# A change to a kernel

A Trainium2 kernel in Tile. Each change is traced through the code before it is run; then its result is given, and at the end why.

## The inputs

From the reference program:

~~~python
D_MODEL = 2048
BATCH = 1
SEQ = 256
DEPTH = 1
MIX_WIDTH = D_MODEL
HEAD_DIM = 128
DSWA_HEADS = (MIX_WIDTH // 2) // HEAD_DIM
DSWA_CONFIGS = ((128, 1), (512, 4), (2048, 16))
ROT_DIM = HEAD_DIM // 4
ROPE_THETA = 500000.0
MLA_HEADS = (MIX_WIDTH // 2) // HEAD_DIM
Q_LORA_RANK = 512
KV_LORA_RANK = 512
QK_NOPE_DIM = 128
QK_ROPE_DIM = 64
V_HEAD_DIM = 128
D_FF = 4 * D_MODEL
Q_BLOCK = 128
NORM_EPS = 1e-6
NEG_INF = -1e30
A_WIDTH = DSWA_HEADS * HEAD_DIM
IN_SPLITS = (A_WIDTH, 2 * A_WIDTH, 3 * A_WIDTH,
             3 * A_WIDTH + Q_LORA_RANK,
             3 * A_WIDTH + Q_LORA_RANK + KV_LORA_RANK)
IN_COLS = 3 * A_WIDTH + Q_LORA_RANK + KV_LORA_RANK + QK_ROPE_DIM
OUT_ROWS = DSWA_HEADS * HEAD_DIM + MLA_HEADS * V_HEAD_DIM
kernel_name = "hybrid_dilated_swa_mla_sandwich"
_drawn_inputs = setup_inputs
def setup_inputs(seed: int = 0) -> dict:
    key = jax.random.key(seed)
    ks = jax.random.split(key, 16)
    f32 = jnp.float32
    def w(k, shape, fan_in):
        return jax.random.normal(k, shape, f32) * (fan_in ** -0.5)
    def gain(k, n):
        return 1.0 + 0.05 * jax.random.normal(k, (DEPTH, n), f32)
    x = jax.random.normal(ks[0], (BATCH, SEQ, D_MODEL), f32)
    offset = jax.random.randint(ks[1], (BATCH, 1), 0, 2048, dtype=jnp.int32)
    positions = offset + jnp.arange(SEQ, dtype=jnp.int32)[None, :]
    return {
        "x": x,
        "positions": positions,
        "norm_attn_pre": gain(ks[2], D_MODEL),
        "norm_attn_post": gain(ks[3], D_MODEL),
        "w_in": w(ks[4], (DEPTH, D_MODEL, IN_COLS), D_MODEL),
        "q_latent_norm": gain(ks[5], Q_LORA_RANK),
        "kv_latent_norm": gain(ks[6], KV_LORA_RANK),
        "w_uq": w(ks[7], (DEPTH, Q_LORA_RANK, MLA_HEADS * (QK_NOPE_DIM + QK_ROPE_DIM)), Q_LORA_RANK),
        "w_ukv": w(ks[8], (DEPTH, KV_LORA_RANK, MLA_HEADS * (QK_NOPE_DIM + V_HEAD_DIM)), KV_LORA_RANK),
        "w_out": w(ks[9], (DEPTH, OUT_ROWS, D_MODEL), OUT_ROWS),
        "norm_mlp_pre": gain(ks[10], D_MODEL),
        "norm_mlp_post": gain(ks[11], D_MODEL),
        "w_up": w(ks[12], (DEPTH, D_MODEL, D_FF), D_MODEL),
        "w_down": w(ks[13], (DEPTH, D_FF, D_MODEL), D_FF),
    }
def setup_inputs(seed=0):
    import zlib
    import numpy as np
    out = dict(_drawn_inputs(seed))
    spreads = {}
    factors = {}
    for name, (base, spread) in spreads.items():
        noise = np.random.default_rng([zlib.crc32(name.encode()), seed]).standard_normal(out[name].shape)
        drawn = base * np.exp(spread * noise) if base else spread * noise
        out[name] = __import__('jax').numpy.asarray(drawn.astype(out[name].dtype))
    for name, factor in factors.items():
        out[name] = (out[name] * factor).astype(out[name].dtype)
    return out
~~~

## The kernel

This version passes the check below. Parts that the changes do not touch are left out, as marked.

~~~python
import numpy as np
import concourse.bass as bass
import concourse.tile as tile
from concourse import mybir
from concourse.masks import make_identity
F32 = mybir.dt.float32
F32R = mybir.dt.float32r
I32 = mybir.dt.int32
BF16 = mybir.dt.bfloat16
AF = mybir.ActivationFunctionType
OP = mybir.AluOpType
PSUM = bass.MemoryType.PSUM
P = 128
D = 2048
S = 256
NB = S // P
KD = D // P
HA = 8
HB = 8
NOPE = 128
RB = 64
RA = 32
QR = 512
KVR = 512
FF = 4 * D
EPS = 1e-6
THETA = 500000.0
CONFIGS = ((128, 1), (512, 4), (2048, 16))
NEG = -1e30
SCALE_A = 128.0 ** -0.5
SCALE_B = float((NOPE + RB)) ** -0.5
CW = 1024
MAGIC = 1.5 * 2.0 ** 23
PI_LO = 3.1415925
# ... lines 35 to 52 left out
RAW_BUFS, W_BUFS, W_AHEAD, AHEAD_NORM = 5, 8, 6, 4
APART = (5, 7)
FINE = 6
X_PIECES = ((2, 1, 1), (3, 2, 2), (5, 4, 3), (8, 7, 3), (11, 10, 3), (14, 13, 3))
N_WARM = 8
B_ORDER = ("k0", "k1", "q0", "k2", "q1", "k3", "q2", "q3")
OUT_PIECES = ((0, 0, 512), (1, 0, 512), (2, 0, 512), (3, 0, 256), (3, 256, 256))
DA = (3.0, 0.5, 3.0, 3.0, 4.0, 3.0, 0.5)
DB = (2.5, 0.5, 2.0, 3.0, 3.0, 2.0)
D_PAIR, D_KR = 3.5, 10.0
D_X0, D_X, D_SS, D_TAB = 8.0, 3.0, 3.0, (14.0, 20.0)
D_NORM, D_HT, D_SECOND = 4.5, 1.5, 4.0
UP_STEP = 2.4
D_BACK, D_TURN, D_NEG, D_LO, D_ADD = 12.0, 8.0, 9.0, 2.0, 26.0
SUMS_AHEAD = 2
UP_PAIRS = [(), *[("ab", "ab2", "ab"), ("ab2", "ab", "ab2")] * 2, ("ab", "ab2", "ab"), ("ab2", "ab", "raw"),
            ("ab", "raw", "raw")]
def up_steps(first, *groups):
    steps = [("k", k) for k in first]
    for i, ks in enumerate(groups):
        steps += [("w", i)] + [("k", k) for k in ks]
    return steps
THREE = up_steps(range(6, 11), (11, 12), (13,), (14, 15))
UP_STEPS = [up_steps(range(16))] + [THREE] * 7
ST = 10 * 256
N_SEVEN = [sum(w == "w" for w, _ in steps) for steps in UP_STEPS]
DOWN_SEVEN = ((7, 9, 11, 13, 15, 19, 21, 23, 27, 29), range(3, 28, 2))
AWAY = range(3, 12, 2)
LATE = 10
SHARED = [k for k in DOWN_SEVEN[0] if k in DOWN_SEVEN[1]]
GT = FF // 512
DOWN_STEPS = [[s for kp in range(2 * GT)
               for s in ([("w", kp)] if kp in ws else [("k", 2 * kp), ("k", 2 * kp + 1)])] for ws in DOWN_SEVEN]
MM = 512 / 2400 + 0.0025
TR = 0.109
class Flow:
    def __init__(self):
        self.clock = 0.0
        self.chains = []
    def start(self, gen, delay=0.0):
        c = [self.clock + delay, gen]
        self.chains.append(c)
        return c
    def spend(self, us):
        self.clock += us
    def pump(self):
        while self.chains:
            c = min(self.chains, key=lambda c: c[0])
            if c[0] > self.clock:
                return
            self._step(c)
    def _step(self, c):
        try:
            c[0] = self.clock + next(c[1])
        except StopIteration:
            self.chains.remove(c)
    def until(self, reached):
        while not reached():
            c = min(self.chains, key=lambda c: c[0])
            self.clock = max(self.clock, c[0])
            self._step(c)
    def finish(self, *chains):
        self.until(lambda: not any(c in self.chains for c in chains))
class Weights:
    def __init__(self, nc, pool, split, bufs, ahead):
        self.nc, self.pool, self.split_fn = nc, pool, split
        self.bufs, self.limit, self.ahead = bufs, bufs, ahead
        self.specs, self.tiles, self.done = [], [], []
        self.first, self.after = {}, {}
    def plan(self, *spec):
        self.specs.append(spec)
        self.done.append(False)
        return len(self.specs) - 1
    def load(self, src, w, name):
        raw = self.pool.tile([P, CW], F32, tag="raw", bufs=RAW_BUFS, name=name)
        out = raw[:, :w]
        if len(src.shape) == 3:
            out = out.rearrange("p (k n) -> p k n", k=src.shape[1])
        self.nc.sync.dma_start(out=out, in_=src)
        return raw
    def emit(self, upto):
        upto = min(upto, self.done.index(False) + self.limit, len(self.specs))
        while len(self.tiles) < upto:
            i = len(self.tiles)
            spec = self.specs[i]
            make = len(spec) == 1
            for f in self.first.pop(i, ()):
                f()
            if not make:
                src, nk, n, g = (*spec, None)[:4]
                w = nk * n
                raw = self.load(src if len(src.shape) == 3 else src.rearrange("(k p) n -> p k n", p=P), w, f"raw{i}")
                for f in self.after.pop(i, ()):
                    f()
            hi = self.pool.tile([P, CW], F32R, tag="hi", bufs=self.bufs, name=f"hi{i}")
            lo = self.pool.tile([P, CW], F32R, tag="lo", bufs=self.bufs, name=f"lo{i}")
            if make:
                spec[0](hi, lo)
                self.tiles.append((hi, lo))
                continue
            def v(t):
                return t[:, :w].rearrange("p (k n) -> p k n", k=nk)
            cuts = [(o, min(o + 512, w)) for o in range(0, w, 512)] if i < FINE else [(0, w)]
            for o, e in cuts:
                self.split_fn(hi[:, o:e], lo[:, o:e], raw[:, o:e], g)
            self.tiles.append((v(hi), v(lo)))
    def get(self, i):
        self.emit(i + 1 + self.ahead)
        return self.tiles[i]
    def free(self, i):
        self.done[i] = True
class Chunk:
    def __init__(self, weights, src, c0, n, kpts, cuts=None, plan=True):
        self.n, self.cuts = n, cuts or [(0, n)]
        self.weights, self.src, self.c0, self.kpts = weights, src, c0, kpts
        self.tiles = []
        self.nk = sum(kpts)
        if plan:
            self.plan(len(kpts))
    def plan(self, n):
        for kp in self.kpts[len(self.tiles):len(self.tiles) + n]:
            k = sum(self.kpts[:len(self.tiles)])
            src = self.src[k * P:(k + kp) * P, self.c0:self.c0 + self.n]
            self.tiles.append((self.weights.plan(src, kp, self.n), k, kp))
class TwoChunk(Chunk):
    def __init__(self, weights, src, c0s):
        self.n, self.cuts, self.nk, self.tiles = 1024, [(0, 512), (512, 512)], KD, []
        two = src[:, c0s[0]:c0s[0] + 2048].rearrange("r (c n) -> r c n", c=2)[:, :, :512]
        for k in range(KD):
            rows = two[k * P:(k + 1) * P]
            if k == 0:
                self.split = [weights.plan(rows[:, c, :], 1, 512) for c in range(2)]
                self.tiles.append((self.split, k, 1))
            else:
                self.tiles.append((weights.plan(rows, 1, 1024), k, 1))
def layer(nc, tc, io):
    flow = Flow()
    def pool(name, side, **kw):
        return tc.alloc_tile_pool(name=name, bufs=1, side=side, **kw)
    con = pool("con", "left")
    spare_con = con.tile([P, 32], F32, name="spare_con")
    wp = pool("wp", "left")
    ps = tc.alloc_tile_pool(name="ps", bufs=1, space=PSUM)
    dram = tc.alloc_tile_pool(name="dram", bufs=1, space=bass.MemoryType.DRAM)
    turn = {}
    def bank(i, name):
        return ps.tile([P, 512], F32, tag=f"bank{i}", bufs=1, name=name)
    def next_bank(first, n, name):
        k = turn[first] = turn.get(first, -1) + 1
        return bank(first + k % n, name)
    def acc_bank(name):
        return next_bank(0, 4, name)
    def tp_bank(name):
        return next_bank(4, 2, name)
    def at_bank(name):
        return next_bank(6, 2, name)
    def mm(out, a, b, start, stop, cost=MM):
        nc.tensor.matmul(out, a, b, start=start, stop=stop)
        flow.spend(cost)
    def transpose(out, a):
        nc.tensor.transpose(out, a, ident)
        flow.spend(TR)
    def split(hi, lo, src, g=None):
        if g is not None:
            return split_gain(hi, lo, src, g)
        nc.scalar.activation(hi, src, AF.Copy)
        nc.vector.tensor_tensor(out=lo, in0=src, in1=hi.bitcast(F32), op=OP.subtract)
    def split_gain(hi, lo, src, g):
        nc.scalar.activation(hi, src, AF.Copy, scale=g)
        nc.vector.scalar_tensor_tensor(
            out=lo, in0=src, scalar=g, in1=hi.bitcast(F32), op0=OP.mult, op1=OP.subtract)
    def tok(t, k, b):
        return t[:, k, b * P:(b + 1) * P]
    weights = Weights(nc, wp, split, W_BUFS, W_AHEAD)
    gcol = con.tile([P, 8 + KD], F32, name="gcol")
    w_in, K2 = io["w_in"], [2] * (KD // 2)
    ch_a = {}
    for half in range(2):
        if not half:
            ch_a[0, "qk"] = TwoChunk(weights, w_in, (0, 1024))
        for i, nm in enumerate("qkv"):
            if half or nm == "v":
                ch_a[half, nm] = Chunk(weights, w_in, i * 1024 + half * 512, 512, K2)
    ch_ckv = Chunk(weights, w_in, 3 * 1024 + QR, KVR + RB, [1] * KD, [(0, 288), (288, 288)])
    ch_cq = Chunk(weights, w_in, 3 * 1024, QR, K2)
    ch_b = []
    for what in B_ORDER:
        pr = int(what[1])
        if what[0] == "k":
            ch_b.append((what, Chunk(weights, io["w_ukv"], pr * 512, 512, [2, 2])))
        else:
            ch_b.append((what, Chunk(weights, io["w_uq"], pr * 384, 384, [2, 2])))
    ch_o = [Chunk(weights, io["w_out"], n * 512, 512, K2, plan=False) for n in range(4)]
    for n, m in ((0, 6), (1, 6), (0, 2), (1, 2), (2, 8), (3, 8)):
        ch_o[n].plan(m)
    def up_weight(j, k):
        return io["w_up"][k * P:(k + 1) * P, j * CW:(j + 1) * CW]
    late = {}
    def seven(load, targets):
        st, tt, H = {}, nc.vector.tensor_tensor, 512
        def fetch():
            ab = st["ab"] = load()
            st["a"], st["b"] = [ab[:, :CW], ab[:, CW:]] if not isinstance(ab, list) else ab
        def sums():
            ab, a, b = st["ab"], st["a"], st["b"]
            t, u = st["t"], st["u"] = targets()
            if not isinstance(ab, list):
                two = [x.rearrange("p (k n) -> p k n", n=H) for x in (t, ab)]
                tt(out=two[0], in0=two[1][:, 0:2, :], in1=two[1][:, 1:4:2, :], op=OP.add)
            else:
                for x, o in ((a, 0), (b, H)):
                    tt(out=t[:, o:o + H], in0=a[:, o:o + H], in1=x[:, H:], op=OP.add)
            tt(out=u[:, :H], in0=t[:, :H], in1=b[:, H:], op=OP.add)
            tt(out=u[:, H:], in0=u[:, :H], in1=b[:, :H], op=OP.add)
        def b11(hi, lo):
            split(hi[:, :H], lo[:, :H], st["a"][:, :H])
        return (fetch, sums), [b11] + [lambda hi, lo, n=n: split(hi, lo, st[n]) for n in "but"]
    def load_two(raw, queue, src):
        queue.dma_start(out=raw.rearrange("p (k n) -> p k n", k=2), in_=src.rearrange("(k p) n -> p k n", p=P))
        return raw
    def seven_up(j, kp):
        def load():
            if UP_PAIRS[j][kp] == "raw":
                return [weights.load(up_weight(j, 2 * kp + i), CW, f"raw_w{j}_{kp}{i}") for i in range(2)]
            return load_two(late[UP_PAIRS[j][kp]], nc.gpsimd if (j, kp) > (1, 0) else nc.sync,
                            io["w_up"][2 * kp * P:(2 * kp + 2) * P, j * CW:(j + 1) * CW])
        return seven(load, lambda: [late["up"].tile([P, CW], F32, tag="T", bufs=2, name=f"{n}{j}_{kp}") for n in "tu"])
    def down_sums(c, kp):
        q = late["st"][:, 2 * CW:2 * CW + 512]
        k = 2 * (kp % 2)
        four_sums(q, uT[kp // 2][:, k:k + 2, :].rearrange("p k s -> p (k s)"))
        left[c, kp] = q
    def down_parts(c, kp):
        st = dpl["dp"].tile([P, CW], F32R, tag="s", bufs=2, name=f"s{c}_{kp}")
        return st, [[st[:, w * 512 + i * P:w * 512 + (i + 1) * P] for w in range(2)] for i in range(4)]
    def down_split(c, kp):
        q = left[c, kp]
        st, left[c, kp] = down_parts(c, kp)
        split(st[:, :512], st[:, 512:], q)
        skeep[kp] = st
    def down_back(c, kp):
        st, left[c, kp] = down_parts(c, kp)
        nc.gpsimd.dma_start(out=st.bitcast(F32), in_=skeep[kp])
    def plan_seven(fetch_sums, fs, after, more=(), late_sums=0, last=()):
        at = max(len(weights.specs) - SUMS_AHEAD, after)
        fetch, sums = fetch_sums
        for n, f in (*more, (0, fetch), (-late_sums, sums), *((0, f) for f in last)):
            weights.first.setdefault(at - n, []).append(f)
        return [weights.plan(f) for f in fs], len(weights.specs)
    wide_u, after = [], 0
    for j in range(FF // CW):
        wide_u.append([])
        for what, k in UP_STEPS[j]:
            if what == "k":
                ts = [weights.plan(up_weight(j, k), 1, CW, *([gcol[:, 8 + k:9 + k]] if j < 2 or k >= 2 * max(N_SEVEN) else []))]
            else:
                ts, after = plan_seven(*seven_up(j, k), after, (), SUMS_AHEAD + 1 if not k and N_SEVEN[j - 1] else 0)
            wide_u[j].append((what, k, ts))
    def down_weight(c, k):
        return io["w_down"][k * P:(k + 1) * P, c * CW:(c + 1) * CW]
    def seven_down(c, kp):
        def load():
            n = DOWN_SEVEN[c].index(kp)
            raw = dpl["ab"]
            if n % 2:
                raw = late["u01" if c else "c"]
            return load_two(raw, nc.gpsimd if c or n > 1 else nc.sync, io["w_down"][2 * kp * P:(2 * kp + 2) * P, c * CW:(c + 1) * CW])
        return seven(load, lambda: [late["st"][:, i * CW:(i + 1) * CW] for i in range(2)])
    dpl, left, skeep, wide_d = {}, {}, {}, []
    for c in range(2):
        wide_d.append([])
        for what, k in DOWN_STEPS[c]:
            if what == "k":
                ts = [weights.plan(down_weight(c, k), 1, CW)]
            else:
                q, parts_q, back = [lambda c=c, k=k, f=f: f(c, k) for f in (down_sums, down_split, down_back)]
                more = {"last": (back,)} if c and k in SHARED else {"more": ((2, q), (1, parts_q))}
                ts, after = plan_seven(*seven_down(c, k), after, **more)
            wide_d[c].append((what, k, ts))
    def in_order(n, apart=(0, 0)):
        f, l = apart[0], n - apart[1]
        return ([(t, b) for b in range(NB) for t in range(f)] + [(t, b) for t in range(f, l) for b in range(NB)]
                + [(t, b) for b in range(NB) for t in range(l, n)])
    def proj(aT, chs, name, order=None, need=None, bank_of=None):
        accs = [[[(bank_of or acc_bank)(f"acc_{name}_{c}_{b}_{i}") for i in range(len(ch.cuts))] for b in range(NB)]
                for c, ch in enumerate(chs)]
        order = order or [(0, t, b) for t, b in in_order(len(chs[0].tiles))]
        left = {(c, b): len(ch.tiles) for c, ch in enumerate(chs) for b in range(NB)}
        uses = {}
        for c, t, b in order:
            ch = chs[c]
            i, k0, kp = ch.tiles[t]
            ws = [weights.get(x) for x in (i if isinstance(i, list) else [i])]
            i = i if isinstance(i, list) else [i]
            if need:
                need(k0 + kp - 1, b)
            if i[0] < FINE:
                hl = [(0, 0), (1, 0)], [(0, 1)]
            else:
                hl = [(0, 0), (0, 1), (1, 0)],
            for g, passes in enumerate(hl):
                for kk in range(kp):
                    k = k0 + kk
                    for j, (o, m) in enumerate(ch.cuts):
                        wt, o = (ws[j], 0) if len(ws) > 1 else (ws[0], o)
                        for p, (x, w) in enumerate(passes):
                            mm(accs[c][b][j][:, :m], tok(aT[x], k, b), wt[w][:, kk, o:o + m],
                               k == 0 and g == 0 and p == 0,
                               k == ch.nk - 1 and g == len(hl) - 1 and p == len(passes) - 1, MM * m / 512)
                    flow.pump()
            left[c, b] -= 1
            for x in i:
                uses[x] = uses.get(x, 0) + 1
                if uses[x] == NB:
                    weights.free(x)
            if not left[c, b]:
                yield c, b, accs[c][b]
    def rstd_of(ss, n, width, name, by=None):
        t = con.tile([P, n], F32, tag="rs_t", bufs=2, name=f"t_{name}")
        r = con.tile([P, n], F32, name=f"rstd_{name}")
        s, e = by or (1.0 / width, EPS)
        nc.vector.tensor_scalar(t, ss, s, e, op0=OP.mult, op1=OP.add)
        nc.gpsimd.tensor_tensor(out=r, in0=t, in1=neg_half.to_broadcast([P, n]), op=OP.pow)
        return r
    mix = pool("mix", "right")
    pa = pool("pa", "right")
    mixT = [mix.tile([P, HA + HB, S], F32R, name=f"mixT_{w}") for w in ("hi", "lo")]
    mix.tile([P, 64], F32, name="mix_pad")
    xT = [pa.tile([P, KD, S], F32R, name=f"xT_{w}") for w in ("hi", "lo")]
    pa.tile([P, 104], F32, name="pa_pad")
    neg_half = con.tile([P, 1], F32, name="neg_half")
    nc.gpsimd.memset(neg_half, -0.5)
    ident = con.tile([P, P], F32, name="ident")
    make_identity(nc, ident)
    warm = con.tile([P, 1], F32, name="warm")
    if N_WARM:
        zero = mix.tile([P, 512], BF16, name="zero")
        nc.vector.memset(zero, 0.0)
        wb = tp_bank("warm")
        for _ in range(N_WARM):
            nc.tensor.matmul(wb, zero[:, :P], zero, start=True, stop=True)
    def x_load(k0, nk):
        raw = wp.tile([P, CW], F32, tag="raw", bufs=RAW_BUFS, name=f"xraw{k0}")
        v = raw[:, :nk * (S + 1)].rearrange("p (k s) -> p k s", k=nk)
        nc.sync.dma_start(out=v, in_=io["xt"][k0 * P:(k0 + nk) * P, :].rearrange("(k p) s -> p k s", p=P))
        return v
    def x_piece(k0, nk):
        v = x_load(k0, nk)
        for kk in range(nk):
            k = k0 + kk
            split_gain(xT[0][:, k, :], xT[1][:, k, :], v[:, kk, :S], v[:, kk, S:S + 1])
    for i, k0, nk in X_PIECES:
        weights.first[i] = [lambda k0=k0, nk=nk: x_piece(k0, nk)]
    nc.scalar.activation(warm, neg_half, AF.Copy)
    x0 = x_load(0, 1)[:, 0]
    def x_first():
        nc.vector.tensor_scalar_mul(xT[0][:, 0, :], x0[:, :S], x0[:, S:])
        nc.vector.scalar_tensor_tensor(out=xT[1][:, 0, :], in0=x0[:, :S], scalar=x0[:, S:],
                                       in1=xT[0][:, 0, :].bitcast(F32), op0=OP.mult, op1=OP.subtract)
    weights.after[0] = [x_first]
    weights.emit(2)
    xs = [mix.tile([P, D], F32, name=f"x{b}") for b in range(NB)]
    cst = mix.tile([P, 704], F32, name="cst")
    freq, bias_a, bias_b = cst[:, 0:192], cst[:, 192:448], cst[:, 448:704]
    pos_i = con.tile([P, NB], I32, name="pos_i")
    trig = mix.tile([P, 2, NB, 96], F32, name="trig")
    ss0 = con.tile([P, NB], F32, name="ss0")
    ss0h = con.tile([P, NB, 2], F32, name="ss0h")
    rstd0 = []
    def prelude():
        yield D_X0
        nc.scalar.dma_start(out=gcol, in_=io["gains"])
        for pc in range(4):
            for b in range(NB):
                c = slice(pc * 512, (pc + 1) * 512)
                nc.sync.dma_start(out=xs[b][:, c], in_=io["x"][b * P:(b + 1) * P, c])
                yield D_X
        yield D_SS
        for b in range(NB):
            for pc in range(2):
                c = slice(pc * 1024, (pc + 1) * 1024)
                junk = pa.tile([P, 1024], BF16, tag="v", name=f"junk0_{b}{pc}")
                nc.scalar.activation(junk, xs[b][:, c], AF.Square, accum_out=ss0h[:, b, pc:pc + 1])
                yield 1.5
        nc.vector.reduce_sum(ss0, ss0h, axis=mybir.AxisListType.X)
        rstd0.append(rstd_of(ss0, NB, D, "pre"))
    def tables():
        yield D_TAB[0]
        nc.scalar.dma_start(out=pos_i, in_=io["pos"])
        nc.scalar.dma_start(out=cst, in_=io["consts"])
        yield D_TAB[1]
        pos_f = con.tile([P, NB], F32, name="pos_f")
        nc.vector.tensor_copy(pos_f, pos_i)
        ang = pa.tile([P, 2, NB, 96], F32, tag="qkT", bufs=2, name="ang")
        kk_ = pa.tile([P, 2, NB, 96], F32, tag="qkT", bufs=2, name="kk_")
        for w in range(2):
            for b in range(NB):
                nc.vector.tensor_scalar_mul(ang[:, w, b, :], freq[:, w * 96:(w + 1) * 96], pos_f[:, b:b + 1])
            nc.vector.tensor_scalar(kk_[:, w], ang[:, w], 1.0 / (2 * np.pi), 0.25 * w, op0=OP.mult, op1=OP.add)
        yield 1.0
        nc.vector.tensor_scalar(kk_, kk_, MAGIC, -MAGIC, op0=OP.add, op1=OP.add)
        for c in (C1, C2, C3):
            nc.vector.scalar_tensor_tensor(out=ang, in0=kk_, scalar=-c, in1=ang, op0=OP.mult, op1=OP.add)
        yield 1.0
        nc.vector.tensor_scalar_add(ang[:, 1], ang[:, 1], float(np.pi / 2))
        nc.vector.tensor_scalar(ang, ang, PI_LO, -PI_LO, op0=OP.min, op1=OP.max)
        yield 4.0
        nc.scalar.activation(trig, ang, AF.Sin)
    def rope(tmp_pool, dst, src, half, nh, first, name):
        w = 2 * half
        def table(i, lo, hi):
            return trig[:, i, :, first + lo:first + hi].unsqueeze(2).to_broadcast([P, NB, nh, hi - lo])
        t1 = tmp_pool.tile([P, NB, nh, w], F32, tag="rp1", bufs=1, name=f"rp1_{name}")
        t2 = tmp_pool.tile([P, NB, nh, w], F32, tag="rp2", bufs=1, name=f"rp2_{name}")
        nc.vector.tensor_tensor(out=t1, in0=src, in1=table(1, 0, w), op=OP.mult)
        nc.vector.tensor_tensor(out=t2[:, :, :, :half], in0=src[:, :, :, half:], in1=table(0, 0, half), op=OP.mult)
        nc.vector.tensor_tensor(out=t2[:, :, :, half:], in0=src[:, :, :, :half], in1=table(0, half, w), op=OP.mult)
        nc.vector.tensor_tensor(out=dst, in0=t1, in1=t2, op=OP.add)
    def softmax_pv(wk, dl, sc, bias, scale, v, head, name):
        s = wk.tile([P, 384], F32, tag="s", bufs=2, name=f"s_{name}")
        st = wk.tile([P, 8], F32, tag="st", bufs=3, name=f"st_{name}")
        spans = ((0, 128, bias[:, 128:256]), (128, 384, bias))
        for i, (a, e, m) in enumerate(spans):
            nc.vector.tensor_tensor_reduce(
                out=s[:, a:e], in0=sc[:, a:e], in1=m, op0=OP.add, op1=OP.max, scale=1.0,
                scalar=-3e38, accum_out=st[:, i:i + 1])
        nc.vector.tensor_scalar_mul(st[:, 2:4], st[:, 0:2], -scale)
        yield dl[2]
        for i, (a, e, m) in enumerate(spans):
            nc.scalar.activation(s[:, a:e], s[:, a:e], AF.Exp, bias=st[:, 2 + i:3 + i], scale=scale,
                                 accum_out=st[:, 4 + i:5 + i])
        yield dl[3]
        nc.vector.reciprocal(st[:, 6:8], st[:, 4:6])
        for i, (a, e, m) in enumerate(spans):
            nc.vector.tensor_scalar_mul(s[:, a:e], s[:, a:e], st[:, 6 + i:7 + i])
        yield dl[4]
        tp = tp_bank(f"pT_{name}")
        for c in range(3):
            transpose(tp[:, c * P:(c + 1) * P], s[:, c * P:(c + 1) * P])
        pT = wk.tile([P, 384], F32, tag="pT", bufs=2, name=f"pT_{name}")
        nc.scalar.activation(pT, tp[:, :384], AF.Copy)
        yield dl[5]
        o = at_bank(f"o_{name}")
        mm(o[:, :S], v[0], pT[:, :S], True, False, 2 * MM)
        mm(o[:, P:S], v[1], pT[:, S:384], False, True, MM)
        split(mixT[0][:, head, :], mixT[1][:, head, :], o[:, :S])
    def heads_a(qkv, half, hs, after):
        while any(c in flow.chains for c in after):
            yield 0.5
        for h in hs:
            nm = f"a{half}{h}"
            tp = tp_bank(f"qkT_{nm}")
            for i, w in enumerate("qk"):
                for b in range(NB):
                    transpose(tp[:, (2 * i + b) * P:(2 * i + b + 1) * P], qkv[w][:, b, h * 128:(h + 1) * 128])
            qkT = pa.tile([P, 512], F32, tag="qkT", bufs=2, name=f"qkT_{nm}")
            nc.vector.tensor_copy(qkT, tp)
            yield DA[0]
            sc = at_bank(f"sc_{nm}")
            mm(sc[:, 0:128], qkT[:, 0:128], qkT[:, 256:384], True, True, MM)
            mm(sc[:, 128:384], qkT[:, 128:256], qkT[:, 256:512], True, True, 2 * MM)
            yield DA[1]
            yield from softmax_pv(pa, DA, sc, bias_a, SCALE_A,
                                  [qkv["v"][:, b, h * 128:(h + 1) * 128] for b in range(NB)], half * 4 + h, nm)
            yield DA[6]
    def evac_a(t, accs, nm, half):
        while pre in flow.chains:
            yield 0.5
        for b in range(NB):
            nc.scalar.activation(t[:, b, :], accs[b][0], AF.Copy, scale=rstd0[0][:, b:b + 1])
        yield 1.0
        while tab in flow.chains:
            yield 0.5
        if nm != "v":
            tv = t.rearrange("p b (h d) -> p b h d", d=128)[:, :, :, :RA]
            rope(pa, tv, tv, RA // 2, 4, 0, f"{nm}{half}")
    pre = flow.start(prelude())
    tab = flow.start(tables())
    heads, evacs = [], []
    for half in range(2):
        qkv = {}
        for nms in (("qk", "v") if not half else "qkv"):
            accs = [acc for _, _, acc in proj(xT, [ch_a[half, nms]], f"{nms}{half}",
                                              bank_of=at_bank if (half, nms) == (0, "v") else None)]
            for i, nm in enumerate(nms):
                t = pa.tile([P, NB, 512], F32, tag=nm, name=f"{nm}_{half}")
                qkv[nm] = t
                evacs.append(flow.start(evac_a(t, [[acc[i]] for acc in accs], nm, half)))
            flow.pump()
        flow.finish(*heads)
        heads = [flow.start(heads_a(qkv, half, hs, evacs), 2.0 + d) for hs, d in (((0, 1), 0.0), ((2, 3), D_PAIR))]
    lat = pool("lat", "left")
    ckv = lat.tile([P, NB, KVR + RB], F32, name="ckv")
    cq = lat.tile([P, NB, QR], F32, name="cq")
    ss1 = con.tile([P, 2, NB], F32, name="ss1")
    rstd1 = {}
    latT = {"kv": [t[:, HA + 4:, :] for t in mixT]}
    def latent(c, i, n, pl):
        for b in range(NB):
            junk = pl.tile([P, 512], BF16, tag="junk", bufs=1, name=f"junk_{n}{b}")
            nc.scalar.activation(junk, c[:, b, :512], AF.Square, accum_out=ss1[:, i, b:b + 1])
        rstd1[n] = rstd_of(ss1[:, i, :], NB, 512, n)
        cT = latT[n]
        for k2 in range(2):
            t = tp_bank(f"c{n}t_{k2}")
            for kk in range(2):
                k = 2 * k2 + kk
                for b in range(NB):
                    transpose(t[:, kk * S + b * P:kk * S + (b + 1) * P], c[:, b, k * P:(k + 1) * P])
            for kk in range(2):
                k = 2 * k2 + kk
                g = (4 if n == "kv" else 0) + k
                split_gain(cT[0][:, k, :], cT[1][:, k, :], t[:, kk * S:(kk + 1) * S], gcol[:, g:g + 1])
            yield 1.0
    for _, b, acc in proj(xT, [ch_ckv], "ckv"):
        for i in range(2):
            nc.scalar.activation(ckv[:, b, i * 288:(i + 1) * 288], acc[i][:, :288], AF.Copy, scale=rstd0[0][:, b:b + 1])
    kv_chain = flow.start(latent(ckv, 0, "kv", lat), 2.0)
    for _, b, acc in proj(xT, [ch_cq], "cq"):
        nc.scalar.activation(cq[:, b, :], acc[0], AF.Copy, scale=rstd0[0][:, b:b + 1])
    flow.finish(kv_chain, *heads)
    pa.release()
    pb = pool("pb", "right")
    krT = pb.tile([P, 2, S], F32, name="krT")
    def shared_key():
        kr = pb.tile([P, NB, 2, RB], F32, name="kr")
        for j in range(2):
            rope(pb, kr[:, :, j:j + 1, :], ckv[:, :, 512:576].unsqueeze(2), RB // 2, 1, 32, f"kr{j}")
        nc.gpsimd.memset(krT, 0.0)
        yield 3.0
        t = tp_bank("krt")
        for b in range(NB):
            transpose(t[:, b * P:(b + 1) * P], kr[:, b].rearrange("p a d -> p (a d)"))
        for j in range(2):
            nc.vector.tensor_copy(krT[j * 64:(j + 1) * 64, j, :], t[j * 64:(j + 1) * 64, :S])
    latT["q"] = [pb.tile([P, 4, S], F32R, name=f"cqT_{w}") for w in ("hi", "lo")]
    pb.tile([P, 104], F32, name="pb_pad")
    q_chain = flow.start(latent(cq, 1, "q", pb), 2.0)
    kr_chain = flow.start(shared_key(), D_KR)
    kT = pb.tile([P, HB, S], F32, name="kT")
    vB = pb.tile([P, NB, HB, 128], F32, name="vB")
    def keys(pr, kb):
        t = tp_bank(f"kt{pr}")
        for h in range(2):
            for b in range(NB):
                transpose(t[:, h * S + b * P:h * S + (b + 1) * P], kb[:, b, h, :])
        nc.vector.tensor_copy(kT[:, 2 * pr:2 * pr + 2, :], t.rearrange("p (h s) -> p h s", h=2))
        yield 0
    def pair_b(pr, qb, after):
        qv = qb.rearrange("p b (h d) -> p b h d", d=192)
        qr = pb.tile([P, NB, 2, RB], F32, tag="qr", bufs=1, name=f"qr{pr}")
        rope(pb, qr, qv[:, :, :, 128:192], RB // 2, 2, 32, f"qr{pr}")
        yield 1.0
        t = tp_bank(f"qt{pr}")
        for h in range(2):
            for b in range(NB):
                transpose(t[:, h * S + b * P:h * S + (b + 1) * P], qv[:, b, h, :128])
        qT = pb.tile([P, 2, S], F32, tag="qT", bufs=2, name=f"qT{pr}")
        nc.vector.tensor_copy(qT, t.rearrange("p (h s) -> p h s", h=2))
        yield 1.5
        t = tp_bank(f"qrt{pr}")
        for b in range(NB):
            transpose(t[:, b * P:(b + 1) * P], qr[:, b].rearrange("p a d -> p (a d)"))
        qrT = pb.tile([P, S], F32, tag="qrT", bufs=2, name=f"qrT{pr}")
# ... lines 617 to 621 left out
        def head(j):
            h = 2 * pr + j
            sc = at_bank(f"sc_b{h}")
            for o, b in ((0, 0), (128, 1)):
                n = (b + 1) * P
                qs = slice(b * P, (b + 1) * P)
                mm(sc[:, o:o + n], qT[:, j, qs], kT[:, h, :n], True, False, (b + 1) * MM)
                mm(sc[:, o:o + n], qrT[:, qs], krT[:, j, :n], False, True, (b + 1) * MM)
            yield DB[1]
            yield from softmax_pv(pb, DB, sc, bias_b, SCALE_B, [vB[:, b, h, :] for b in range(NB)], HA + h, f"b{h}")
        second = flow.start(head(1), D_PAIR)
        yield from head(0)
# ... lines 634 to 636 left out
    for what, ch in ch_b:
        pr = int(what[1])
        if what[0] == "k":
            kb = pb.tile([P, NB, 2, 128], F32, tag="kb", bufs=1, name=f"kb{pr}")
            for _, b, acc in proj(latT["kv"], [ch], f"ukv{pr}"):
                av = acc[0].rearrange("p (h w d) -> p h w d", h=2, w=2)
                nc.scalar.activation(kb[:, b], av[:, :, 0, :], AF.Copy, scale=rstd1["kv"][:, b:b + 1])
                nc.scalar.activation(vB[:, b, 2 * pr:2 * pr + 2, :], av[:, :, 1, :], AF.Copy, scale=rstd1["kv"][:, b:b + 1])
            k_chain[pr] = flow.start(keys(pr, kb), 2.0)
        else:
            flow.finish(q_chain)
            qb = pb.tile([P, NB, 384], F32, tag="qb", bufs=2, name=f"qb{pr}")
            for _, b, acc in proj(latT["q"], [ch], f"uq{pr}"):
                nc.scalar.activation(qb[:, b, :], acc[0][:, :384], AF.Copy, scale=rstd1["q"][:, b:b + 1])
            after = [kr_chain, k_chain[pr]] + ([pair_chain[pr - 1]] if pr else [])
            pair_chain[pr] = flow.start(pair_b(pr, qb, after), 2.0)
    ssy = [con.tile([P, 4], F32, name=f"ssy{b}") for b in range(NB)]
    ssx = [con.tile([P, 4], F32, name=f"ssx{b}") for b in range(NB)]
    gg4, gg = con.tile([P, 4], F32, name="gg4"), con.tile([P, 1], F32, name="gg")
    ssr = [con.tile([P, 2], F32, name=f"ssr{b}") for b in range(NB)]
    rstd2 = [None] * NB
    parts = [0] * NB
    def out_evac(n, b, a):
        po, yg, g_post = late["po"], late["yg"], late["g_post"]
        c = slice(n * 512, (n + 1) * 512)
        junk = po.tile([P, 512], BF16, tag="junk", bufs=1, name=f"junko{n}{b}")
        nc.scalar.activation(junk, a, AF.Square, accum_out=ssy[b][:, n:n + 1])
        nc.vector.tensor_tensor(out=yg[b][:, c], in0=a, in1=g_post[:, c], op=OP.mult)
    pw, pwi = [con.tile([P, NB], F32, name=n) for n in ("pw", "pwi")]
    pws = con.tile([P, 4, NB], F32, name="pws")
    pwk, pwn = dram.tile([P, NB], F32, name="pwk"), spare_con[:, :NB]
    xkeep = [dram.tile([P, D], F32, name=f"xkeep{b}") for b in range(NB)]
    def by_quarter(rows):
        return rows.rearrange("(t q) d -> q t d", q=4)
    def powers():
        po, g_post = late["po"], late["g_post"]
        yield 8.0
        for n in range(4):
            junk = po.tile([P, 512], BF16, tag="junk", bufs=1, name=f"junkg{n}")
# ... lines 676 to 683 left out
        nc.vector.tensor_scalar_mul(pwi, pwi, 0.5)
        nc.gpsimd.dma_start(out=pwk, in_=pwi)
        for i, (v, c) in enumerate(((pwi, 1.0 / D), (pwi, EPS), (pw, EPS))):
            nc.vector.scalar_tensor_tensor(out=pws[:, i, :], in0=v, scalar=c, in1=v, op0=OP.mult, op1=OP.mult)
        for q in range(4):
            nc.gpsimd.dma_start(out=pwn[32 * q:32 * q + 32], in_=by_quarter(pwk)[q])
        for b in range(NB):
            for c in (slice(0, CW), slice(CW, D)):
                nc.vector.tensor_scalar_mul(xs[b][:, c], xs[b][:, c], pw[:, b:b + 1])
                yield 1.5
    def residual(b):
# ... lines 695 to 697 left out
        def update(ns):
            cs = [slice(n * 512, (n + 1) * 512) for n in ns]
            for c in cs:
                nc.vector.scalar_tensor_tensor(out=xs[b][:, c], in0=yg[b][:, c], scalar=r, in1=xs[b][:, c],
                                               op0=OP.mult, op1=OP.add)
        update((0, 1))
        yield D_NORM
        for n in range(4):
            t = tp_bank(f"ht{n}{b}")
            for k in range(4):
                transpose(t[:, k * P:(k + 1) * P], xs[b][:, n * 512 + k * P:n * 512 + (k + 1) * P])
            tv = t.rearrange("p (k s) -> p k s", k=4)
            if n in (0, 1):
                update((n + 2,))
            split(hT[0][:, 4 * n:4 * n + 4, b * P:(b + 1) * P], hT[1][:, 4 * n:4 * n + 4, b * P:(b + 1) * P], tv)
            parts[b] += 1
            yield D_HT
        nc.sync.dma_start(out=xkeep[b], in_=xs[b])
        for n in range(4):
            c = slice(n * 512, (n + 1) * 512)
            junk = po.tile([P, 512], BF16, tag="junk", bufs=1, name=f"junkx{n}{b}")
# ... lines 719 to 724 left out
    def heads_done(k, b):
        if k >= HA:
            flow.finish(pair_chain[(k - HA) // 2])
    def h_done(k, b):
        flow.until(lambda: 4 * parts[b] > k)
    res = [None] * NB
    for ns in ((0, 1), (2,), (3,)):
        if len(ns) == 2:
            order = [(c, t, b) for ts in (range(6), range(6, 8)) for c in range(2) for t in ts for b in range(NB)]
        else:
            order = [(0, t, b) for t, b in in_order(8, (0, APART[0] if ns == (3,) else 0))]
        for c, b, acc in proj(mixT, [ch_o[n] for n in ns], f"o{ns[0]}", order, heads_done):
            n = ns[c]
            if not late:
# ... lines 739 to 742 left out
                late["hT"] = [hp.tile([P, KD, S], F32R, name=f"hT_{w}") for w in ("hi", "lo")]
                po = late["po"] = pool("po", "right")
                late["g_post"] = po.tile([P, D], F32, name="g_post")
                nc.sync.dma_start(out=late["g_post"],
                                  in_=io["norm_attn_post"].partition_broadcast(P).rearrange("p o d -> p (o d)"))
                late["yg"] = [po.tile([P, D], F32, name=f"yg{b}") for b in range(NB)]
# ... lines 749 to 757 left out
    def u_tile(j):
        if j not in uT:
            if j in (0, 1, 10, 11, 12, 13):
                t2 = late["u01" if j < 2 else "ab2" if j < 12 else "ab"][:, j % 2 * CW:(j % 2 + 1) * CW]
            else:
                tag = {"tag": "T", "bufs": 2} if j > 13 else {"tag": f"uT{j}", "bufs": 1}
                t2 = late["up"].tile([P, CW], F32, name=f"uT{j}", **tag)
            uT[j] = t2.rearrange("p (k s) -> p k s", k=4)
        return uT[j]
    def up_evac(j, b, acc, order):
        yield UP_STEP * order
        if j < GT - 2:
            r = late["up"].tile([P, 512], F32, tag="r", bufs=3, name=f"r{j}_{b}")
        else:
            r = u_tile(j)[:, 2 * b:2 * b + 2, :].rearrange("p k s -> p (k s)")
        nc.scalar.activation(r, acc, AF.Relu, scale=rstd2[b])
        nc.scalar.activation(r, r, AF.Square)
        keep = dram.tile([P, 512], F32, name=f"rkeep{j}_{b}")
        nc.scalar.dma_start(out=keep.rearrange("(a t) (q c) -> (t q) a c", a=4, q=4),
                            in_=r.rearrange("m (a c) -> m a c", a=4))
        flow.start(turn_u(j, b, keep), D_BACK + (8.0 if (j, b) == (GT - 1, NB - 1) else 0.0))
    turned = set()
    def turn_u(j, b, keep):
# ... lines 781 to 783 left out
        else:
            x = late["up"].tile([P, 512], F32, tag="r", bufs=3, name=f"x{j}_{b}")
        nc.scalar.dma_start(out=x, in_=keep)
        yield D_TURN
        nc.vector.transpose(u_tile(j)[:, :, b * P:(b + 1) * P].rearrange("p k (q t) -> p k q t", q=4),
# ... lines 789 to 793 left out
    def lo_away(g):
        ukeep[g] = dram.tile([P, CW], F32, name=f"ukeep{g}")
        u = uT[g].rearrange("p k s -> p (k s)")
        for h in range(2):
            c = slice(h * 512, (h + 1) * 512)
            t = late["up"].tile([P, 512], F32, tag="r", bufs=3, name=f"neg{g}_{h}")
            nc.scalar.activation(t.bitcast(F32R), u[:, c], AF.Copy, scale=-1.0)
            yield 1.0
            nc.scalar.dma_start(out=ukeep[g][:, c], in_=t)
# ... lines 803 to 809 left out
        for h in range(2):
            c = slice(h * 512, (h + 1) * 512)
            nc.gpsimd.dma_start(out=ukeep[g][:, c], in_=u[:, c], accum_op=OP.add)
            yield 2.0 if g < LATE else 10.0
    def split_u(c, g):
        flow.until(lambda: g in turned)
        if (c, g) == (0, 0):
            uh, ul = [wp.tile([P, CW], F32R, tag=w, bufs=W_BUFS, name=f"u{w}0").rearrange("p (k s) -> p k s", k=4)
                      for w in ("hi", "lo")]
        else:
            uh = dpl["dp"].tile([P, 4, S], F32R, tag="uhi", bufs=2, name=f"uhi{c}_{g}")
            ul = u_lo.pop((c, g), None) or lo_tile(c, g)
        u, h, l = [x.rearrange("p k s -> p (k s)") for x in (uT[g], uh, ul)]
        if c and g or g in AWAY:
            nc.scalar.activation(h, u, AF.Copy)
            if not c:
                load_lo(c, g, ul)
# ... lines 827 to 830 left out
    def lo_tile(c, g):
        if c and g > 3 and g % 4 in (0, 3):
            return late["up"].tile([P, 4, S], F32R, tag="uT4" if g % 4 else "uT2", bufs=1, name=f"ulo{c}_{g}")
        return dpl["dp"].tile([P, 4, S], F32R, tag="ulo", bufs=2, name=f"ulo{c}_{g}")
    def load_lo(c, g, ul=None):
        if ul is None:
            ul = u_lo[c, g] = lo_tile(c, g)
        nc.gpsimd.dma_start(out=ul.rearrange("p k s -> p (k s)").bitcast(F32), in_=ukeep[g])
    def keep_u(g):
        ukeep[g] = dram.tile([P, CW], F32, name=f"ukeep{g}")
        nc.sync.dma_start(out=ukeep[g], in_=us[0, g][1].rearrange("p k s -> p (k s)").bitcast(F32))
    def keep_s(kp):
        st, skeep[kp] = skeep[kp], dram.tile([P, CW], F32, name=f"skeep{kp}")
        nc.sync.dma_start(out=skeep[kp], in_=st.bitcast(F32))
    def four_sums(q, f):
        tt = nc.vector.tensor_tensor
        fs, qs = [x.rearrange("p (k s) -> p k s", s=P) for x in (f, q)]
        tt(out=qs[:, 0:2], in0=fs[:, 0:2], in1=fs[:, 1:4:2], op=OP.subtract)
        tt(out=qs[:, 2], in0=qs[:, 0], in1=fs[:, 3], op=OP.add)
        tt(out=qs[:, 3], in0=fs[:, 2], in1=qs[:, 2], op=OP.subtract)
    sums = []
    def left_sums(kp):
# ... lines 853 to 858 left out
        fs, qs = [x.rearrange("p (k s) -> p k s", s=P) for x in (f, q)]
        keep = kp >= min(N_SEVEN[1:])
        n = 512 if keep else 384
        tt(out=qs[:, 0], in0=fs[:, 0], in1=fs[:, 1], op=OP.subtract)
        tt(out=qs[:, 3] if keep else fs[:, 1], in0=fs[:, 1], in1=fs[:, 3], op=OP.subtract)
        tt(out=qs[:, 1], in0=qs[:, 0], in1=fs[:, 3], op=OP.add)
        tt(out=qs[:, 2], in0=fs[:, 2], in1=qs[:, 1], op=OP.subtract)
        st = [late["st"][:, 768 * kp + i * n:768 * kp + (i + 1) * n] for i in range(2)]
        yield 3.0
        for t, x in ((hs, f), (st, q[:, :n])):
            nc.scalar.activation(t[0], x, AF.Copy)
        yield 1.5
        for t, x in ((hs, f), (st, q[:, :n])):
            tt(out=t[1], in0=x, in1=t[0].bitcast(F32), op=OP.subtract)
        s3, s2, s4, *s1 = [[t[:, i * P:(i + 1) * P] for t in st] for i in range(n // P)]
        sums.append((s3, s1[0] if keep else [t[:, P:S] for t in hs], s2, s4))
        yield 0.5
    def all_sums():
        for kp in range(2):
            yield from left_sums(kp)
        yield 8.0
        yield from left_sums(2)
    def three(out, a, w, first, last):
        for i, (x, y) in enumerate(((0, 0), (0, 1), (1, 0))):
            mm(out, a[x], w[y], first and i == 0, last and i == 2)
    def seven_products(ts, left, accs, m, first, last, m_first=False):
        (a11, a12, a22), (s3, s1, s2, s4) = left
        prods = ((a11, 0, 0, 1), (a12, 1, 0, (0, 0)), (s4, 1, 1, (0, 1)), (s2, 2, 0, 6), (a22, 2, 1, (1, 0)),
# ... lines 887 to 889 left out
        for p, (a, i, half, to) in enumerate(prods):
# ... lines 891 to 897 left out
    def close(c, m):
        tt = nc.vector.tensor_tensor
        nc.scalar.activation(c[0], m[1], AF.Copy)
        for out, x, y, op in ((1, m[6], c[0], OP.subtract), (2, m[7], c[1], OP.subtract),
                              (3, m[5], c[2], OP.subtract), (1, m[5], c[1], OP.add)):
            tt(out=c[out], in0=x, in1=y, op=op)
        return dict(zip(PARTS, c))
    def closing():
        return [late["c"][:, i * 512:(i + 1) * 512] for i in range(4)]
    PARTS = ((0, 0), (0, 1), (1, 0), (1, 1))
    evac = []
    for j in range(FF // CW):
        at = {bn: 4 * (j % 2) + i for i, bn in enumerate(PARTS)}
# ... lines 911 to 918 left out
        for t, b in order:
            what, k, tiles = steps[t]
            if (j, t, b) == (0, 8, 0):
# ... lines 922 to 925 left out
                late["st"] = late["up"].tile([P, ST], F32R, tag="st", bufs=1, name="st")
                for n in ("ab", "ab2", "c", "u01"):
                    late[n] = late["up"].tile([P, 2 * CW], F32, name=n)
# ... lines 929 to 968 left out
    ssd = [con.tile([P, 4], F32, name=f"ssd{b}") for b in range(NB)]
    def down_mm(c, u, k, b, n, w, first, last):
        three(y[b][2 * c + n], [tok(u[x], k % 4, b) for x in range(2)], [t[:, 0, n * 512:n * 512 + 512] for t in w],
              first, last)
    def spare(i, n):
        return uT[i + n // 2].rearrange("p k s -> p (k s)")[:, (n % 2) * 512:(n % 2) * 512 + 512]
    def square(n, b, of=None):
        junk = dpl["dp"].tile([P, 512], BF16, tag="junk", bufs=1, name=f"junkd{n}{b}")
        nc.scalar.activation(junk, y[b][n] if of is None else of, AF.Square, accum_out=ssd[b][:, n:n + 1])
    def gain(n, b):
        yg[n, b] = spare(2 * b, n)
        nc.vector.tensor_tensor(out=yg[n, b], in0=y[b][n], in1=spare(4, n), op=OP.mult)
    def final(b):
        part = con.tile([P, 2], F32, name=f"part{b}")
# ... lines 983 to 985 left out
        t = con.tile([P, 1], F32, tag="rs_f", bufs=2, name=f"t_fin{b}")
        r = con.tile([P, 1], F32, name=f"rstd_fin{b}")
# ... lines 988 to 1011 left out
    def load_gain(n, out):
        nc.sync.dma_start(out=out, in_=io["norm_mlp_post"][:, n * 512:(n + 1) * 512]
                          .partition_broadcast(P).rearrange("p o d -> p (o d)"))
    def half_evac(more, g_half):
        order = [(b, n) for n in range(2) for b in range(NB)]
        for b, n in order:
            yg[n, b] = more[b, n]
            nc.vector.tensor_tensor(out=yg[n, b], in0=y[b][n], in1=yg[n, b], op=OP.add)
        added[0] = True
        yield 20.0
        for b, n in order:
            square(n, b, yg[n, b])
            yield 4.0
            nc.vector.tensor_tensor(out=yg[n, b], in0=yg[n, b], in1=g_half[n], op=OP.mult)
            yield 1.0
    added = [False]
    def three_more(out, a, w):
        for x, z in ((0, 0), (0, 1), (1, 0)):
            nc.tensor.matmul(out, a[x], w[z], start=False, stop=(x, z) == (1, 0), skip_group_check=True)
            flow.spend(MM)
    hp.release()
    dp = dpl["dp"] = pool("dp", "left")
    late["st"] = up.tile([P, ST], F32, tag="st", bufs=1, name="st_down")
    dpl["ab"] = dp.tile([P, 2 * CW], F32, name="ab_down")
    us, loaded = {(0, 0): u_next}, [0]
    for c in range(2):
        for i, (b, n) in enumerate(PARTS):
            y[b][2 * c + n] = bank(4 * c + i, f"y{b}{2 * c + n}")
        accs = {(b, n): y[b][2 * c + n] for b, n in PARTS}
        ws = DOWN_SEVEN[c]
        for t, (what, k, tiles) in enumerate(wide_d[c]):
# ... lines 1043 to 1075 left out
            if (c, what, k) == (0, "k", 36):
                g_half = [late["up"].tile([P, 512], F32, tag="r", bufs=3, name=f"g_half{n}") for n in range(2)]
# ... lines 1078 to 1130 left out
def build(nc, arrays):
    io = {n: nc.dram_tensor(f"in_{n}", a.shape, mybir.dt.from_np(a.dtype), kind="ExternalInput").ap()
          for n, a in arrays.items()}
    io["out"] = nc.dram_tensor("out_0", (S, D), F32, kind="ExternalOutput").ap()
    with tile.TileContext(nc) as tc, tc.manual_schedule():
        layer(nc, tc, io)
def kernel(**inputs):
    import concourse.bacc as bacc
    from concourse.bass_utils import run_bass_kernel_spmd
    nc = bacc.Bacc("TRN2", target_bir_lowering=False, num_devices=1)
    arrays = arrays_of({n: np.asarray(v) for n, v in inputs.items()})
    build(nc, arrays)
    r = run_bass_kernel_spmd(nc, [{f"in_{n}": a for n, a in arrays.items()}], core_ids=[0])
    return r.results[0]["out_0"].reshape(1, S, D)
~~~

## The check

Each version is built for the chip and then run in the instruction-level simulator with its race detector on. The run must end, and the outputs must be finite and agree with the reference within bounds. A version can fail by a data race, a semaphore race, a deadlock, NaN or inf, wrong values, a read of memory that it has not written, or a refusal by the build. The simulator fills memory that was never written with NaN and refuses most reads of bytes that still belong to an earlier tile. Tile gives a tile its slot at its first write; tiles of one tag take their slots in the order in which the code first writes them, while other ready work may be reordered; a deadlock over slots is found when the kernel is built.

## Change 1, to the kernel above

~~~diff
--- before.py
+++ after.py
@@ -443,8 +443,8 @@
         yield D_TAB[1]
         pos_f = con.tile([P, NB], F32, name="pos_f")
         nc.vector.tensor_copy(pos_f, pos_i)
-        ang = pa.tile([P, 2, NB, 96], F32, tag="qkT", bufs=2, name="ang")
-        kk_ = pa.tile([P, 2, NB, 96], F32, tag="qkT", bufs=2, name="kk_")
+        print('ANG',round(flow.clock,1)); ang = pa.tile([P, 2, NB, 96], F32, tag="q", name="ang")
+        kk_ = pa.tile([P, 2, NB, 96], F32, tag="k", name="kk_")
         for w in range(2):
             for b in range(NB):
                 nc.vector.tensor_scalar_mul(ang[:, w, b, :], freq[:, w * 96:(w + 1) * 96], pos_f[:, b:b + 1])
@@ -457,7 +457,7 @@
         nc.vector.tensor_scalar_add(ang[:, 1], ang[:, 1], float(np.pi / 2))
         nc.vector.tensor_scalar(ang, ang, PI_LO, -PI_LO, op0=OP.min, op1=OP.max)
         yield 4.0
-        nc.scalar.activation(trig, ang, AF.Sin)
+        print('SIN',round(flow.clock,1)); nc.scalar.activation(trig, ang, AF.Sin)
     def rope(tmp_pool, dst, src, half, nh, first, name):
         w = 2 * half
         def table(i, lo, hi):
@@ -501,16 +501,10 @@
             yield 0.5
         for h in hs:
             nm = f"a{half}{h}"
-            tp = tp_bank(f"qkT_{nm}")
-            for i, w in enumerate("qk"):
-                for b in range(NB):
-                    transpose(tp[:, (2 * i + b) * P:(2 * i + b + 1) * P], qkv[w][:, b, h * 128:(h + 1) * 128])
-            qkT = pa.tile([P, 512], F32, tag="qkT", bufs=2, name=f"qkT_{nm}")
-            nc.vector.tensor_copy(qkT, tp)
-            yield DA[0]
-            sc = at_bank(f"sc_{nm}")
-            mm(sc[:, 0:128], qkT[:, 0:128], qkT[:, 256:384], True, True, MM)
-            mm(sc[:, 128:384], qkT[:, 128:256], qkT[:, 256:512], True, True, 2 * MM)
+            qT, kT = [qkv[w][:, :2, h * P:(h + 1) * P] for w in "qk"]
+            print('SC',nm,round(flow.clock,1)); sc = at_bank(f"sc_{nm}")
+            mm(sc[:, 0:128], qT[:, 0], kT[:, 0], True, True, MM)
+            mm(sc[:, 128:384], qT[:, 1], kT, True, True, 2 * MM)
             yield DA[1]
             yield from softmax_pv(pa, DA, sc, bias_a, SCALE_A,
                                   [qkv["v"][:, b, h * 128:(h + 1) * 128] for b in range(NB)], half * 4 + h, nm)
@@ -519,13 +513,30 @@
         while pre in flow.chains:
             yield 0.5
         for b in range(NB):
-            nc.scalar.activation(t[:, b, :], accs[b][0], AF.Copy, scale=rstd0[0][:, b:b + 1])
+            out, a = t[:, b + (nm != "v"), :], accs[b][0]
+            if nm != "v":
+                out, a = [v.rearrange(f"p ({o}) -> p a h c", a=4, h=4) for v, o in ((out, "a h c"), (a, "h a c"))]
+            nc.scalar.activation(out, a, AF.Copy, scale=rstd0[0][:, b:b + 1])
         yield 1.0
         while tab in flow.chains:
             yield 0.5
-        if nm != "v":
-            tv = t.rearrange("p b (h d) -> p b h d", d=128)[:, :, :, :RA]
-            rope(pa, tv, tv, RA // 2, 4, 0, f"{nm}{half}")
+        if nm == "v":
+            return
+        tv = t[:, 1:, :128].rearrange("p b (h d) -> p b h d", d=RA)
+        rope(pa, tv, tv, RA // 2, 4, 0, f"{nm}{half}")
+        keeps = [dram.tile([P, 512], F32, name=f"keep{nm}{half}{b}") for b in range(NB)]
+        yield 2.0
+        for b in range(NB):
+            nc.gpsimd.dma_start(out=keeps[b].rearrange("(a t) (q c) -> (t q) a c", a=4, q=4),
+                                in_=t[:, b + 1, :].rearrange("m (a c) -> m a c", a=4))
+        yield 5.0
+        for b in range(NB):
+            nc.gpsimd.dma_start(out=t[:, b + 1, :], in_=keeps[b])
+        yield 8.0
+        for b in range(NB):
+            nc.vector.transpose(t[:, b, :].rearrange("p (h t q) -> p h q t", h=4, q=4),
+                                t[:, b + 1, :].rearrange("p (q h c) -> p h q c", q=4, h=4))
+            yield 1.0
     pre = flow.start(prelude())
     tab = flow.start(tables())
     heads, evacs = [], []
@@ -535,7 +546,7 @@
             accs = [acc for _, _, acc in proj(xT, [ch_a[half, nms]], f"{nms}{half}",
                                               bank_of=at_bank if (half, nms) == (0, "v") else None)]
             for i, nm in enumerate(nms):
-                t = pa.tile([P, NB, 512], F32, tag=nm, name=f"{nm}_{half}")
+                print('ALLOC',nm,half,round(flow.clock,1)); t = pa.tile([P, NB + (nm != "v"), 512], F32, tag=nm, name=f"{nm}_{half}")
                 qkv[nm] = t
                 evacs.append(flow.start(evac_a(t, [[acc[i]] for acc in accs], nm, half)))
             flow.pump()
~~~

### Trace

1. The hunks in order.
   - `tables()`: `ang` moves from `tag="qkT"` to `"q"`, and `kk_` moves to `"k"`, both in `pa` with one slot each; a print is added.
   - Sin line: a print only.
   - `heads_a`: the q/k transposes, the `qkT` tile and copy, and `yield DA[0]` go. The score matmuls read `qkv["q"]` and `qkv["k"]` directly.
   - `evac_a`: q/k land at block `b + 1` with columns permuted. Then rope, a trip through DRAM `keeps`, and `nc.vector.transpose` into block `b`, with yields 2, 5, 8, 1, 1.
   - Allocation: q/k become `[P, 3, 512]`; `bufs` is still 1.

2. Is the permutation right? The evacuation turns columns (h a c) into (a h c), c of 32. The store maps token m = 4t+q, column (a, c') to keep row 32a+t, column 128q+c'. After reload, partition 32a+t holds columns (q h c). Each 32x32 block (h, q) turns into partition 32a+c, column 128h+4t+q. That is feature by token, head h in columns 128h to 128h+127. `t[:, 1:, :128]` is a=0, the first 32 features of each head, which equals `RA`. The layout matches `qT[:, 0]`, `kT[:, 0]` and the two-block `kT`, with 128 and 256 columns into `sc`.

3. Who writes the new bytes? Block `b` is read by scores only after its transpose. Transpose b=0 reads block 1 and writes block 0; b=1 reads block 2 and writes block 1, after b=0 has read it. Tile tracks that overlap. The transpose is DVE, SBUF to SBUF, in 32-blocks, as the Trainium skill describes on the VectorE page. Space: q and k grow by 2048 bytes each per partition, while the two `qkT` slots of 2048 bytes disappear. The balance is zero.

4. Can q_0 be written before `ang` is done with its slot? Count the clock in u = `MM`. The first projection takes 16·2·6 = 192u, pumping every 6u after u=60. `tables` steps at 4, 72, 168 (`ang`), 174, 180, then 198.5, run at 201: Sin. `prelude` steps at 4, 42, 58, 72, 90, 108, 126, 144, 162, 180, then 195, 204, 213, 222 and ends at 231. `evac_a` waits on `pre`, so the q_0 write comes at 231, after Sin at 201. `kk_` is finished sooner. This handover is in order.

5. When do the half 0 heads start? `evac_a` for q and k: write at 231, rope at 237, store at 249, reload at 273, due 310.1. The v projection ends at 288, and the heads start with due times 297.3 and 313.5. They poll `after`. Transposes are emitted at 312 and 318, and the evacuations leave the chains at 324. Both head chains begin there.

6. First heads, a00 and a02. A: `sc` at 324 (cost 3u), reduce at 330, exp at 345, reciprocal at 360, pT transposes at 381, due again at 396.4. B: `sc` at 327, reduce at 333, exp at 348, reciprocal at 363, transposes at 382.5, due at 397.9. Each set of three transposes costs 1.5u.

7. When is q_1 first written? Its projection starts at 288 and has 96 matmuls. The interleaved PE work before the end is 6u of scores and 3u of transposes, giving an end at 393.0. Then `flow.start(evac_a(...))` and `flow.pump()` run before `flow.finish(*heads)`. `pre` is gone, so the two ACT `nc.scalar.activation(out, a, AF.Copy, ...)` writes of q_1 are emitted at 393, before either chain has reached its second head. Heads a01 and a03 have yet to read q_0.

8. Does emitting the q_1 write ahead of a q_0 read already block? q_1 shares the single `q` slot, so its write must await q_0's last read. That alone is harmless if the remaining PE reads need nothing behind that ACT write. The old version had such a case: by the same count its projection plus last pump ends near 405, with head a03's q transposes due at 407.4. They use `tp_bank`, whose earlier readers were already emitted, and the o split of a02 was also emitted before q_1. PE could finish those reads while ACT waited.

9. What do the remaining reads need now? `flow.finish` steps A at 396.4: `o = at_bank("o_a00")`, two PV matmuls, then `split(mixT...)`, whose first instruction is `nc.scalar.activation(hi, src, AF.Copy)`. That is on ACT, behind the q_1 write. Next `sc = at_bank("sc_a01")`. Count `at_bank`: v0 accumulators 6, 7; sc_a00 6; sc_a02 7; o_a00 6; o_a02 7; sc_a01 6; sc_a03 7. So sc_a01 takes bank 6 from o_a00 and cannot be written until o_a00's split has read it.

10. Follow the cycle. ACT's q_1 write waits for q_0's last reads, including the sc_a01 matmuls. The sc_a01 matmuls wait for bank 6. Bank 6 waits for the ACT split of o_a00. That split sits behind the q_1 write on ACT, and the Trainium skill's PSUM page states that ScalarE's queue is strict FIFO; `tc.manual_schedule()` keeps the written order. sc_a03 closes a second cycle through bank 7. The margin is not thin: the q_1 write is at 393, the first o only at 396.4, and its scores later still.

11. Remaining places. The DRAM round trip uses fresh `keeps` per half and block, and the gpsimd reload is tracked through the tile. The rest of the second-half evacuations lies beyond the cycle. The prints do not touch the device. The score operands are SBUF F32 with partitions in dim 0. Nothing there comes before the cycle.

12. Weighing: layout, space and the `ang` handover close. The longer evacuation delays the heads, and the second heads' direct reads of q_0 now stand behind `at_bank` splits on ACT. The cycle follows from the fixed emission order rather than from timing on the chip. The forecast is a deadlock over the `q` slot, most likely found at the build.

Verdict before the run: it deadlocks (chance of passing: 6 in 100).

### Result

The version deadlocked.

~~~text
DeadlockException: Deadlock detected!
Tile raw44_1060 (needed by I-1061, InstDMACopy from kernel.py::131) is waiting for a slot of tag 'raw' of pool 'wp' (bufs=5); all of that tag's slots are held by raw39_910, raw40_964, raw41_986, raw42_1012, raw43_1030.
Tile q_1_905 (needed by I-906, InstActivation from kernel.py::519) is waiting for a slot of tag 'q' of pool 'pa' (bufs=1); all of that tag's slots are held by q_0_524.
Tile sc_a01_937 (needed by I-938, InstMatmult from kernel.py::210) is waiting for a slot of tag 'bank6' of pool 'ps' (bufs=1); all of that tag's slots are held by o_a00_919.
If the tiles on a line above must be live at the same time, raise bufs= for their tag or give some of them another tag.
  line 1153, in kernel: build(nc, arrays)
  line 1146, in build: with tile.TileContext(nc) as tc, tc.manual_schedule():
~~~

## Trying a fix

Step 10 found it: `q_1_905` waits for `q_0_524`, whose remaining read `sc_a01_937` waits for `o_a00_919` in `bank6`, whose split follows I-906 on ACT; `raw44_1060` queues behind. A repair must emit half 0's remaining head work before any half 1 evacuation.

~~~diff
--- before.py
+++ after.py
@@ -546,4 +546,5 @@
             accs = [acc for _, _, acc in proj(xT, [ch_a[half, nms]], f"{nms}{half}",
                                               bank_of=at_bank if (half, nms) == (0, "v") else None)]
+            flow.finish(*heads)
             for i, nm in enumerate(nms):
                 print('ALLOC',nm,half,round(flow.clock,1)); t = pa.tile([P, NB + (nm != "v"), 512], F32, tag=nm, name=f"{nm}_{half}")
~~~

After q's half 1 projection, both head chains now emit every score, PV product and split before the q_1, k_1 or v_1 evacuations, so each single slot's old reads come first. Accumulators stay in banks 0 and 1, which heads do not use; space is unchanged, and the older finish becomes idle. The remaining risk is the strided transpose and DRAM trip, whose values the deadlock hid. Chance of passing: 83 in 100.

The patched version passed the check.

The run confirms that emitting half 0's heads before q_1's evacuation removes the deadlock, and that layout and DRAM trip pass; the patched version was not run on a chip. It cures the fault but adds more order than q_1 needs: by the emission order the remaining score steps would do, so the "must" above is too strong. Given up is the interleaving of those heads with the k_1 projection. A wait inside `evac_a` was another place.

## Why change 1 failed

One slot in `pa` means the next tile's first write waits for every read of the last. An in-order ScalarE queue, which the PSUM page of the Trainium skill states, together with `tc.manual_schedule()`, which keeps the written order, then makes emission order decide. Before the change the last readers were transposes into `tp_bank`, all emitted before the `q_1` write; the change starts the heads later, behind a longer evacuation, and made the last readers scores in `at_bank`, released by later ScalarE splits.

On a chip. The build stops while the instructions are being ordered, so no program exists and nothing reaches a chip.

The trace in hindsight. The forecast of a deadlock was right. Steps 7, 9 and 10 decided it: the `q_1` write at 393 units of `MM`, before the first `o`, and `sc_a01` on bank 6 after `o_a00`.

One detail of step 9 is false: `flow.finish` does not step head a00. `flow.finish(*heads)` stands after the whole loop over `nms` in the failing version, so the `k_1` projection comes next and one of its pumps emits `o_a00`. The message agrees, since `raw39_910` lies between `q_1_905` and `o_a00_919`.

Step 6 also misses that `c[0] = self.clock + next(c[1])` reads the clock before the step spends its time. Head B's reduce, exp and reciprocal therefore fall at 330, 345 and 360, and the due times after the pT transposes are 394.9 and 396.4, not 396.4 and 397.9. The pump at 396 in the `k_1` projection emits `o_a00`. Both due times are still after 393, by 1.9 units at the nearest, so step 10's "margin is not thin" is too strong; the order and the cycle stand.

Step 8's count of the old version has the same slip and is false. Head a03's q transposes follow `o_a02` in one pump, at about 399, and the `q_1` write comes at about 410. No read of `q_0` was left behind that write, so the old version did not hold the case that step 8 describes.

Step 10's claim that `tc.manual_schedule()` keeps the written order rested on no printed text; the named tiles agree with it. Its second cycle, through bank 7, is not in the message and was not run alone. The patched version keeps the layout, the DRAM round trip and the `ang` handover through `q` that steps 2, 3, 4 and 11 closed, so its pass supports them in the simulator.

To carry over. When the last readers of a single-slot tile change or come later, list what those readers now need, here a rotating PSUM bank, and check whether any instruction that frees it is emitted on the same in-order queue behind the first write of the slot's next tile.
